# A change to a kernel

A Trainium2 kernel in raw Bass. Each change is traced through the code before it is run; then its result is given, and at the end why.

## The inputs

From the reference program:

~~~python
D_MODEL = 2048
BATCH = 1
SEQ = 256
DEPTH = 1
CONV_WIDTH = D_MODEL // 2
CONV_K = 3
HEAD_DIM = 128
ATTN_WIDTH = D_MODEL // 2
N_HEADS = ATTN_WIDTH // HEAD_DIM
D_FF = 4 * D_MODEL
BLOCK_Q = 128
EPS = 1e-6
SPLIT_SIZES = (CONV_WIDTH, CONV_WIDTH, CONV_WIDTH,
               ATTN_WIDTH, ATTN_WIDTH, ATTN_WIDTH,
               N_HEADS, D_MODEL, D_MODEL)
IN_COLS = sum(SPLIT_SIZES)
SPLIT_POINTS = tuple(int(v) for v in np.cumsum(SPLIT_SIZES)[:-1])
MIX_WIDTH = D_MODEL
ATTN_WIDTH_2 = MIX_WIDTH // 2
ATTN_HEADS = ATTN_WIDTH_2 // HEAD_DIM
POOL_WIDTH = MIX_WIDTH - ATTN_WIDTH_2
POOL_WINDOWS = (2, 4, 8, 16)
POOL_GROUPS = len(POOL_WINDOWS)
POOL_GROUP_WIDTH = POOL_WIDTH // POOL_GROUPS
IN_WIDTH = 3 * ATTN_WIDTH_2 + POOL_WIDTH
MOBA_BLOCK = 256
MOBA_TOPK = 3
Q_CHUNK = 64
REL_BUCKETS = 32
REL_MAX_DIST = 1024
D_FF_2 = 256 * ((8 * D_MODEL // 3 + 255) // 256)
CONV_WIDTH_2 = 3
NEG = -1e30
_drawn_inputs = setup_inputs
def setup_inputs(seed=0):
    out = dict(first_inputs(seed))
    for name, value in second_inputs(seed + 1).items():
        if name != "x":
            out[name + "_2"] = value
    return out
def setup_inputs(seed=0):
    import zlib
    import numpy as np
    out = dict(_drawn_inputs(seed))
    spreads = {}
    factors = {'b_gate': 8.0,
     'g_mlp': 3.001,
     'attn_norm_g_2': 4.535,
     'q_norm_g_2': 8.0,
     'k_norm_g_2': 8.0,
     'ffn_norm_g_2': 4.358,
     'conv_b_2': 8.0}
    for name, (base, spread) in spreads.items():
        noise = np.random.default_rng([zlib.crc32(name.encode()), seed]).standard_normal(out[name].shape)
        drawn = base * np.exp(spread * noise) if base else spread * noise
        out[name] = __import__('jax').numpy.asarray(drawn.astype(out[name].dtype))
    for name, factor in factors.items():
        out[name] = (out[name] * factor).astype(out[name].dtype)
    return out
~~~

## The kernel

This version passes the check below. Parts that the changes do not touch are left out, as marked.

~~~python
import concourse.bass as bass
from concourse import mybir
from contextlib import ExitStack
P = 128
T = 256
D = 2048
NKC = D // P
CW = 1024
FF2 = 5632
FT = FF2 // P
EPS = 1e-6
SCALE = 128.0 ** -0.5
NR = 5
NS = 5
AHEAD = NS - 1
UNIT = 1024
C_ID, C_J, C_TRI, C_ONE, C_M, C_IC = 0, 128, 256, 384, 512, 768
C_N = 832
class Queue:
    def __init__(self, sem):
        self.sem, self.n, self.prog, self.seen = sem, 0, [], {}
    def wait(self, deps):
        for d in deps:
            if d is None:
                continue
            if isinstance(d, list):
                self.wait(d)
                continue
            sem, value = d
            if self.seen.get(id(sem), 0) < value:
                self.seen[id(sem)] = value
                self.prog.append(("wait", sem, value))
    def do(self, method, *args, after=(), inc=True, chain=False, **kw):
        self.wait(after)
        if chain:
            self.wait([self.now])
        self.prog.append(("op", method, args, kw, (self.sem, 1) if inc else None))
        if inc:
            self.n += 1
        return self.now
    def dma(self, method, out, in_, sem, after=(), **kw):
        self.wait(after)
        self.prog.append(("op", method, (out, in_), kw, (sem, 16)))
    def step(self, method, *args, after=(), **kw):
        return self.do(method, *args, after=after, chain=True, **kw)
    @property
    def now(self):
        return (self.sem, self.n)
    def play(self, eng):
        for step in self.prog:
            if step[0] == "wait":
                eng.wait_ge(step[1], step[2])
            else:
                ins = step[1](*step[2], **step[3])
                if step[4]:
                    ins.then_inc(*step[4])
def build(nc, io):
    f32, f32r = mybir.dt.float32, mybir.dt.float32r
    ALU, AF, AX = mybir.AluOpType, mybir.ActivationFunctionType, mybir.AxisListType.X
    add, sub, mul, mx = ALU.add, ALU.subtract, ALU.mult, ALU.max
    ctx = ExitStack()
    with ctx:
        def sb(name, shape, dt=f32, c=ctx):
            return c.enter_context(nc.sbuf_tensor(name, shape, dt))
        def sem(name):
            return ctx.enter_context(nc.semaphore(name))
        RAW = sb("RAW", [P, NR, UNIT])
        WH = sb("WH", [P, NS, UNIT], f32r)
        WL = sb("WL", [P, NS, UNIT], f32r)
        XT = sb("XT", [P, 2, D])
        XHL = sb("XHL", [P, NKC, 2 * T], f32r)
        TA = sb("TA", [P, 4, T])
        TB = sb("TB", [P, 4, 272])
        TC = sb("TC", [P, 4, 272])
        PB = sb("PB", [P, 4, 384])
        PT = sb("PT", [P, 4, 384])
        VEC = sb("VEC", [P, 512])
        CONST = sb("CONST", [P, C_N])
        RB = sb("RB", [P, T])
        SM = sb("SM", [P, 128])
        NC = sb("NC", [P, 64])
        DG = sb("DG", [P, 2, P])
        SQ = sb("SQ", [P, 512])
        with ExitStack() as c:
            Q1 = sb("Q1", [P, 8, T], c=c)
            K1 = sb("K1", [P, 8, T], c=c)
            V1 = sb("V1", [P, 2, 1024], c=c)
            SEL = sb("SEL", [40, 8, P], f32r, c=c)
            CR = sb("CR", [40, T], f32r, c=c)
            LF2 = sb("LF2", [P, 2, 40], c=c)
            FTR = sb("FTR", [16, T], c=c)
        with ExitStack() as c:
            sb("QKpad", [P, 4096], c=c)
            OH = sb("OH", [32, 512], c=c)
            RELT = sb("RELT", [32, 8], c=c)
            ER = sb("ER", [8, 384], c=c)
            VR = sb("VR", [P, 4, P], c=c)
        with ExitStack() as c:
            sb("SQpad", [P, 2048], c=c)
            SQA = sb("SQA", [P, 4, T], c=c)
            SQB = sb("SQB", [P, 4, T], c=c)
        MHL = sb("MHL", [P, NKC, 2 * T], f32r)
        with ExitStack() as c:
            sb("QK2pad", [P, 4096], c=c)
            GF = sb("GF", [P, D], c=c)
        with ExitStack() as c:
            Q2 = sb("Q2", [P, 8, T], c=c)
            K2 = sb("K2", [P, 8, T], c=c)
            V2 = sb("V2", [P, 2, 1024], c=c)
            BIAS = sb("BIAS", [P, 8, T], c=c)
        AHL = sb("AHL", [P, 8, 2 * T], f32r)
        CHL = sb("CHL", [P, 8, 2 * T], f32r)
        PS = ctx.enter_context(nc.psum_tensor("PS", [P, 8, 512], f32))
        ERD = nc.dram_tensor("er_scratch", [8, 384], f32).ap()
        ID = CONST[:, C_ID:C_ID + P]
        ONE = CONST[:, C_ONE:C_ONE + P]
        M = CONST[:, C_M:C_M + T]
        s_raw = [sem(f"s_raw{i}") for i in range(NR)]
        s_x = [sem(f"s_x{i}") for i in range(5)]
        s_id, s_gm = sem("s_id"), sem("s_gm")
        s_vr = sem("s_vr")
        s_const = sem("s_const")
        s_rel = sem("s_rel")
        s_er = sem("s_er")
        s_wp = sem("s_wp")
        s_gf = sem("s_gf")
        s_out = [sem("s_out0"), sem("s_out1")]
        PE = Queue(sem("s_pe"))
        V = Queue(sem("s_dve"))
        A = Queue(sem("s_act"))
        SP = Queue(None)
        mm, tt, ts = nc.tensor.matmul, nc.vector.tensor_tensor, nc.vector.tensor_scalar
        stt = nc.vector.scalar_tensor_tensor
        act = nc.scalar.activation
        def over4(ap, n=4):
            return ap[:, None, :].to_broadcast([P, n, ap.shape[-1]])
        units = []
        w1 = io["w_in"][0]
        w2 = io["w_in_2"][0]
        made = {}
        def stream(w, row0, kcs, col0, ncols, per):
            key = (w.tensor.name, w.offset, row0, tuple(kcs), col0, ncols)
            if key not in made:
                made[key] = []
                for i in range(0, len(kcs), per):
                    r = row0 + kcs[i] * P
                    src = w[r:r + per * P, col0:col0 + ncols].rearrange("(k p) n -> p k n", p=P)
                    units.append((src, per, ncols))
                    made[key].append((len(units) - 1, kcs[i:i + per]))
            return made[key]
        def weight_order():
            k16, k8 = list(range(NKC)), list(range(8))
            def put(w, ks, col, row0=0):
                stream(w, row0, ks, col, 512, 2)
# ... lines 155 to 166 left out
            for g in range(4):
                put(io["w_mix_out"][0], k16, 512 * g)
            for seg in range(4):
                for g in range(4):
                    put(io["w_ff1"][0], k16, 2048 * seg + 512 * g)
                for g in range(4):
                    put(io["w_ff2"][0], k16, 512 * g, 2048 * seg)
            for c in (0, 1024, 512, 1536, 3072, 3584):
                put(w2, k16, c)
# ... lines 176 to 182 left out
            for what, si, g in FFN2:
                if what == "gate":
                    put(io["w_up_2"][0], k16, 512 * g)
                elif what == "val":
                    put(io["w_up_2"][0], k16, FF2 + 512 * g)
                else:
                    g0, g1 = SEGS[si]
                    put(io["w_down_2"][0], list(range(4 * (g1 - g0))), 512 * g, 512 * g0)
# ... lines 191 to 193 left out
        SEGS = ((0, 3), (3, 7), (7, 11))
# ... lines 195 to 203 left out
        WO_ORDER = [8, 9, 10, 11, 0, 1, 2, 3, 12, 13, 14, 15, 4, 5, 6, 7]
        POOL_AT = (8, 14)
# ... lines 206 to 208 left out
        def wview(buf, u):
            _, per, n = units[u]
            return buf[:, u % (NR if buf is RAW else NS), 0:per * n].rearrange("p (k n) -> p k n", k=per)
        def paired(u):
            return WH[:, u % NS, 0:NKC * 16].rearrange("p (k n) -> p k n", k=NKC)
        def load_to(u):
            while state["load"] <= min(u, len(units) - 1):
                i = state["load"]
                SP.dma(nc.sync.dma_start, wview(RAW, i), units[i][0], s_raw[i % NR], after=[raw_free.get(i - NR)])
                state["load"] += 1
        def split_to(u):
# ... lines 220 to 231 left out
        free = [[], []]
# ... lines 233 to 235 left out
        tk = {}
        def later(gen):
            pending.append(gen)
        def pump():
            if pending:
                try:
                    next(pending[0])
                except StopIteration:
                    pending.pop(0)
                    evac_done[0] = V.now
        def flush():
            while pending:
                pump()
        def need(key, d=None):
            d = tk if d is None else d
            while key not in d:
                assert pending, key
                pump()
            return d[key]
        def side():
            s = turn[0]
            while free[s] is None:
                assert pending
                pump()
            PE.wait([free[s]])
            free[s] = None
            return s, 4 * s
        def take():
            s, b = side()
            turn[0] ^= 1
            return s, b
        def feature_item(parts, src, tok, mid=(), small=False):
            s, b = side() if small else take()
            mid = dict(mid)
            for n, (u, kcs, banks, first, last) in enumerate(parts):
                split_to(u)
                PE.wait([split_done[u]])
                h, l = wview(WH, u), wview(WL, u)
                for k, kc in enumerate(kcs):
                    PE.wait([need(kc, tok)])
                    for j, bank in enumerate(banks):
                        st = first and k == 0
                        en = last and k == len(kcs) - 1
                        PE.do(mm, PS[:, b + bank, :], h[:, k, j * P:(j + 1) * P], src[:, kc, :],
                              start=st, stop=False, inc=False)
                        end = j == len(banks) - 1 and k == len(kcs) - 1
                        t = PE.do(mm, PS[:, b + bank, 0:T], l[:, k, j * P:(j + 1) * P], src[:, kc, 0:T],
                                  start=False, stop=en, inc=end)
                hl_free[u] = t
                split_to(u + AHEAD)
                pump()
                pump()
                if n in mid:
                    for fn in mid[n]:
                        fn()
            if not small:
                flush()
            return s, b, t
        def f_item():
            (u, kcs), = stream(w1, 0, ALLK, C0["f"], 8, 16)
            s, b = take()
            split_to(u)
            PE.wait([split_done[u]])
            for kc in kcs:
                t = PE.do(mm, PS[0:16, b, :], paired(u)[:, kc, :], XHL[:, kc, :], start=kc == 0, stop=kc == NKC - 1,
                          inc=kc == NKC - 1)
            hl_free[u] = t
            split_to(u + AHEAD)
            def rest():
                tk["ft"] = V.step(nc.vector.tensor_reduce, FTR[:], PS[0:16, b, :].rearrange("p (h t) -> p t h", h=2),
                                  AX, add, after=[t])
                free[s] = [tk["ft"]]
                yield
            later(rest())
        def wide(w, row0, kcs, col0):
            st = stream(w, row0, kcs, col0, 512, 2)
            return [(u, k, range(4), i == 0, i == len(st) - 1) for i, (u, k) in enumerate(st)]
        def token_item(units_, src, tok, n, mid=(), at=None):
            s, b = at or take()
            mid = dict(mid)
            total = sum(len(k) for _, k in units_)
            seen = 0
            for i, (u, kcs) in enumerate(units_):
                split_to(u)
                PE.wait([split_done[u]])
                h, l = wview(WH, u), wview(WL, u)
                for k, kc in enumerate(kcs):
                    PE.wait([need(kc, tok)])
                    seen += 1
                    for tb in range(2):
                        xh = src[:, kc, tb * P:(tb + 1) * P]
                        xl = src[:, kc, T + tb * P:T + (tb + 1) * P]
                        o = PS[:, b + tb, 0:n]
                        PE.do(mm, o, xh, h[:, k, :], start=seen == 1, stop=False, inc=False)
                        PE.do(mm, o, xh, l[:, k, :], start=False, stop=False, inc=False)
                        t = PE.do(mm, o, xl, h[:, k, :], start=False, stop=seen == total,
                                  inc=tb == 1 and k == len(kcs) - 1)
                hl_free[u] = t
                split_to(u + AHEAD)
                pump()
                pump()
                if i in mid:
                    for fn in mid[i]:
                        fn()
            flush()
            return s, b, t
        def fold(s, b, t):
            a = A.step(nc.scalar.copy, TA[:], PS[:, b:b + 4, T:2 * T], after=[t, evac_done[0]])
            v = V.step(tt, TA[:], TA[:], PS[:, b:b + 4, 0:T], add, after=[a])
            free[s] = [v]
            return v
        def fold_scaled(it, r, rt):
            v = fold(*it)
            yield
            v = V.step(tt, TA[:], TA[:], over4(r), mul, after=[v, rt])
            yield
            return v
        def split4(dst, c0, after, tok):
            a = A.step(act, dst[:, c0:c0 + 4, 0:T], TA[:], AF.Copy, after=after)
            v = V.step(tt, dst[:, c0:c0 + 4, T:2 * T], TA[:], dst[:, c0:c0 + 4, 0:T].bitcast(f32), sub, after=[a])
            for c in range(4):
                tok[c0 + c] = v
        def split_gain(dst, c, src, col, after):
            a = A.do(act, dst[:, c, 0:T], src, AF.Copy, scale=VEC[:, col:col + 1], after=after)
            return V.do(stt, dst[:, c, T:2 * T], src, VEC[:, col:col + 1], dst[:, c, 0:T].bitcast(f32), mul, sub,
                        after=[a])
        def rsqrt(dst, ms, tmp, t):
            a = A.step(act, dst, ms, AF.Ln, after=[t])
            a = A.step(act, dst, dst, AF.Exp, scale=-0.5, after=[a])
            v = V.step(tt, tmp, dst, dst, mul, after=[a])
            yield
            v = V.step(tt, tmp, tmp, ms, mul, after=[v])
            v = V.step(ts, tmp, tmp, -0.5, 1.5, mul, add, after=[v])
            yield
            return V.step(tt, dst, dst, tmp, mul, after=[v])
        SUM1, SUM2 = NC[:, 0:8], NC[:, 8:16]
        MS, MS2, TMP = NC[:, 16:18], NC[:, 18:20], NC[:, 20:22]
        R = {n: NC[:, 24 + 2 * i:26 + 2 * i] for i, n in enumerate(("r1", "r2", "rf", "r3", "r4"))}
        def squares(sums, g, n, t):
            for tb in range(2):
                a = A.step(act, SQ[:, 0:n], XT[:, tb, n * g:n * g + n], AF.Square,
                           accum_out=sums[:, 4 * tb + g:4 * tb + g + 1], after=[t])
            return a
        def mean_square(dst, sums, t, eps, k=4):
            v = V.step(nc.vector.tensor_reduce, dst, sums.rearrange("p (b g) -> p b g", b=2)[:, :, 0:k], AX, add,
                       after=[t])
            return V.step(ts, dst, dst, 1.0 / D, eps, mul, add, after=[v])
        def diagonal(key, t):
            for tb in range(2):
                v = V.step(ts, DG[:, tb, :], ID, R[key][:, tb:tb + 1], None, mul, after=[t, spread_read[0]])
            return v
        def norm_columns(key, skey, k=4):
            t = need(skey)
            def rest():
                v = mean_square(MS, SUM1, t, EPS, k)
                v = yield from rsqrt(R[key], MS, TMP, v)
                tk[key, "column"] = v
                tk[key, "diagonal"] = diagonal(key, v)
                yield
            later(rest())
        spread_read = [None]
        def spread_item(key):
            t = need((key, "diagonal"))
            s, b = side()
            PE.wait([t])
            for tb in range(2):
                e = PE.do(mm, PS[:, b, tb * P:(tb + 1) * P], ONE, DG[:, tb, :], start=True, stop=True, inc=tb == 1)
            spread_read[0] = e
            def rest():
                tk[key] = V.step(nc.vector.tensor_copy, RB[:], PS[:, b, 0:T], after=[e])
                free[s] = [tk[key]]
                yield
            later(rest())
        def split_bank(dst, c, ps, col, after, tok):
            a = [A.do(act, dst[:, c + i, 0:T], ps[:, T * i:T * i + T], AF.Copy, scale=VEC[:, col + i:col + i + 1],
                      after=after) for i in range(2)][-1]
            for i in range(2):
                tok[c + i] = V.do(stt, dst[:, c + i, T:2 * T], ps[:, T * i:T * i + T], VEC[:, col + i:col + i + 1],
                                  dst[:, c + i, 0:T].bitcast(f32), mul, sub, after=[a])
            return tok[c + 1]
        def turn_x_item(g, gain, tok):
            t = need(("x", g))
            s, b = side()
            PE.wait([t])
            for i in range(4):
                for tb in range(2):
                    o = (i % 2) * T + tb * P
                    e = PE.do(nc.tensor.transpose, PS[:, b + i // 2, o:o + P],
                              XT[:, tb, 512 * g + P * i:512 * g + P * i + P], ID, inc=i == 3 and tb == 1)
            def rest():
                for n in range(2):
                    c = 4 * g + 2 * n
                    v = split_bank(XHL, c, PS[:, b + n, :], gain + c, [e], tok)
                    yield
                free[s] = [v]
                tk["turned", g] = v
            later(rest())
        def v_evac(it, key, dst, col0, rc, extra=None):
            s, b, t = it
            for tb in range(2):
                a = A.do(act, dst[:, tb, col0:col0 + 512], PS[:, b + tb, :], AF.Copy, scale=R[rc][:, tb:tb + 1],
                         after=[t, tk[rc, "column"], extra])
            free[s] = [a]
            tk[key] = a
            yield
        def proj_evac(it, key, dst, c0, rkey, scale=1.0, extra=None):
            v = fold(*it)
            yield
            tk[key] = V.step(stt, dst[:, c0:c0 + 4, :], TA[:], scale, over4(RB[:]), mul, mul,
                             after=[v, tk[rkey], extra])
            yield
# ... lines 447 to 465 left out
        def turn_item(key, pkey):
            pt = need(pkey)
            s, b = side()
            PE.wait([pt])
            for h in range(4):
                for dst, src in ((0, 256), (128, 0), (256, 128)):
                    e = PE.do(nc.tensor.transpose, PS[:, b + h, dst:dst + P], PB[:, h, src:src + P], ID,
                              inc=h == 3 and dst == 256)
            pb_free[0] = e
            def rest():
                a = A.step(nc.scalar.copy, PT[:], PS[:, b:b + 4, 0:384], after=[e, pt_free[0]])
                free[s] = [a]
                tk[key] = a
                yield
            later(rest())
        def pv_item(h0, vv, dst, keys, tok):
            after = [need(k) for k in keys]
            s, b = side()
            PE.wait([after])
            for h in range(4):
                c = (h0 + h) * P
                PE.do(mm, PS[:, b + h, 0:T], vv[:, 0, c:c + P], PT[:, h, 0:T], start=True, stop=False, inc=False)
                e = PE.do(mm, PS[:, b + h, P:T], vv[:, 1, c:c + P], PT[:, h, T:384], start=False, stop=True,
                          inc=h == 3)
            pt_free[0] = e
            def rest():
                a = A.step(act, dst[:, h0:h0 + 4, 0:T], PS[:, b:b + 4, 0:T], AF.Copy, after=[e])
                v = V.step(tt, dst[:, h0:h0 + 4, T:2 * T], PS[:, b:b + 4, 0:T],
                           dst[:, h0:h0 + 4, 0:T].bitcast(f32), sub, after=[a])
                free[s] = [v]
                for h in range(4):
                    tok[h0 + h] = v
                yield
            later(rest())
        def residual_evac(it, g, key=None, scaled=None):
            s, b, t = it
            x4 = XT[:, :, 512 * g:512 * g + 512]
            if scaled:
                for tb in range(2):
                    v = V.step(stt, XT[:, tb, 512 * g:512 * g + 512], XT[:, tb, 512 * g:512 * g + 512],
                               R[scaled][:, tb:tb + 1], PS[:, b + tb, :], mul, add,
                               after=[t, tk[scaled, "column"]])
            else:
                v = V.step(tt, x4, x4, PS[:, b:b + 2, :], add, after=[t])
            free[s] = [v]
            tk["x", g] = v
            yield
# ... lines 513 to 516 left out
        xd = io["x"][0].rearrange("(t p) n -> p t n", p=P)
        A.dma(nc.scalar.dma_start, CONST[:, 0:P], io["const"][:, 0:P], s_id)
        A.dma(nc.scalar.dma_start, VR[0:16, 0, :], io["g_mix"].rearrange("a (r c) -> (a r) c", c=P), s_gm)
        x_piece = [0, 1, 2, 2, 3, 3, 4, 4]
        for i, (c0, c1) in enumerate(((0, 256), (256, 512), (512, 1024), (1024, 1536), (1536, 2048))):
            SP.dma(nc.sync.dma_start, XT[:, :, c0:c1], xd[:, :, c0:c1], s_x[i])
        load_to(NR - 1)
        SP.dma(nc.sync.dma_start, CONST[:, P:C_N], io["const"][:, P:C_N], s_const)
        def table(name):
            A.prog.append(("op", nc.scalar.preload_act_table_set, (name,), {}, None))
        LN_EXP, LN, SIG = "natural_log_exp_and_others", "natural_log", "sigmoid_and_others"
        G_MIX, G_MLP, G_FIN, G_AT2, G_FF2, B_GATE, P_SC, Q_G, K_G = 0, 16, 32, 48, 64, 80, 112, 120, 121
        CONV1, CB2 = 128, 152
        def cw2(j, t):
            n = j * 88 + t
            return 256 + n if n < 256 else 240 + n - 256
        def rows(ap):
            return ap.rearrange("a (r c) -> (a r) c", c=P)
        c2 = rows(io["conv_w_2"][0])
        loads = [(16, rows(io["g_mlp"])), (32, io["g_final"].rearrange("(r c) -> r c", c=P)),
# ... lines 537 to 540 left out
        for at, src in loads:
            r = at % P
            SP.dma(nc.sync.dma_start, VR[r:r + src.shape[0], at // P, :], src, s_vr)
        vr_t = (s_vr, 16 * len(loads))
        table(LN_EXP)
        SP.dma(nc.sync.dma_start, SM[:, 64:72], io["b_f"].to_broadcast([P, 8]), s_rel)
        SP.dma(nc.sync.dma_start, RELT[:], io["rel_bias_2"].rearrange("h b -> b h"), s_rel,
              allow_slow_non_contiguous=True)
        SP.dma(nc.sync.dma_start, OH[:], io["onehot"], s_rel)
        rel_t = (s_rel, 48)
        def vec_item():
            s, b = side()
            PE.wait([(s_const, 16), vr_t])
            for g, n in enumerate((122, 120, 128, 128)):
                t = PE.do(nc.tensor.transpose, PS[:, b, g * P:g * P + n], VR[0:n, g, :], ID[0:n, 0:n], inc=g == 3)
            V.step(nc.vector.tensor_copy, VEC[:, 16:122], PS[:, b, 16:122], after=[t])
            V.step(nc.vector.tensor_copy, VEC[:, 128:248], PS[:, b, 128:248])
            v = V.step(nc.vector.tensor_copy, VEC[:, 256:512], PS[:, b, 256:512])
            free[s] = [v]
        ALLK = list(range(NKC))
        K8 = list(range(8))
        xtok = {}
        pend = []
        PE.wait([(s_id, 16)])
        for u in range(8):
            if u == 1:
                PE.wait([(s_gm, 16)])
                t = PE.do(nc.tensor.transpose, PS[:, 7, 0:16], VR[0:16, 0, :], ID[0:16, 0:16])
                gm_t = V.do(nc.vector.tensor_copy, VEC[:, 0:16], PS[:, 7, 0:16], after=[t])
            PE.wait([(s_x[x_piece[u]], 16), gm_t if u == 7 else None])
            for c in range(2):
                for tb in range(2):
                    e = PE.do(nc.tensor.transpose, PS[:, u, c * T + tb * P:c * T + (tb + 1) * P],
                              XT[:, tb, (2 * u + c) * P:(2 * u + c + 1) * P], ID, inc=c == 1 and tb == 1)
            pend.append(e)
        first = wide(w1, 0, ALLK, C0["q"])
        for u in range(8):
            v = split_bank(XHL, 2 * u, PS[:, u, :], G_MIX + 2 * u, [pend[u], gm_t], xtok)
            free[u // 4] = [v]
            if u < NS:
                split_to(u)
        def first_squares():
            for g in range(4):
                tk["sum", 0] = squares(SUM1, g, 512, (s_x[4], 16))
                yield
            tk["sum"] = tk["sum", 0]
        later(first_squares())
        def w1_item(name, half=0, mid=()):
            return feature_item(wide(w1, 0, ALLK, C0[name] + 512 * half), XHL, xtok, mid)
        def rel_item():
            s, b = side()
            PE.wait([rel_t])
            e = PE.do(mm, PS[0:8, b, 0:384], RELT[:], OH[:, 0:384], start=True, stop=True)
            v = V.step(nc.vector.tensor_copy, ER[:], PS[0:8, b, 0:384], after=[e])
            free[s] = [v]
            A.dma(nc.scalar.dma_start, ERD, ER[:], s_er, after=[v])
        er_t = (s_er, 16)
        it = feature_item(first, XHL, xtok, {4: [lambda: norm_columns("r1", "sum")], 7: [lambda: spread_item("r1")]})
        later(proj_evac(it, "q0", Q1, 0, "r1", SCALE))
        it = w1_item("k", 0, {2: [vec_item], 3: [rel_item]})
        later(proj_evac(it, "k0", K1, 0, "r1"))
        V.step(tt, SEL[:], ID[0:40, 0:8, None].to_broadcast([40, 8, P]), ID[0:40, 32:40, None].to_broadcast([40, 8, P]),
               add, after=[(s_id, 16)])
        V.step(tt, SM[0:16, 88:96], ID[0:16, 0:8], ID[0:16, 8:16], add)
        lf_zero = V.step(nc.vector.memset, LF2[:], 0.0)
        f_item()
        Z, AB, MN = SM[:, 40:56], SM[:, 72:88], SM[:, 24:40]
        def log_f_item():
            t = need("ft")
            s, b = side()
            PE.wait([t, lf_zero])
            for tb in range(2):
                e = PE.do(mm, PS[:, b, 8 * tb:8 * tb + 8], FTR[:, tb * P:(tb + 1) * P], SM[0:16, 88:96],
                          start=True, stop=True, inc=tb == 1)
            def rest():
                for tb in range(2):
                    v = V.step(stt, Z[:, 8 * tb:8 * tb + 8], PS[:, b, 8 * tb:8 * tb + 8], R["r1"][:, tb:tb + 1],
                               SM[:, 64:72], mul, add, after=[e, tk["r1", "column"], rel_t])
                free[s] = [v]
                v = V.step(ts, AB, Z, -1.0, None, mul, after=[v])
                v = V.step(tt, AB, AB, Z, mx, after=[v])
                a = A.step(act, AB, AB, AF.Exp, scale=-1.0, after=[v])
                table(LN)
                a = A.step(act, AB, AB, AF.Ln, bias=ONE[:, 0:1], after=[a, (s_const, 16)])
                table(LN_EXP)
                v = V.step(ts, MN, Z, 0.0, None, ALU.min, after=[v])
                yield
                for c in (0, 32):
                    tk["lf"] = V.step(tt, LF2[:, :, c:c + 8], MN.rearrange("p (a h) -> p a h", a=2),
                                      AB.rearrange("p (a h) -> p a h", a=2), sub, after=[v, a])
                yield
            later(rest())
        TRI = CONST[:, C_TRI:C_TRI + P]
        TRI1 = CONST[:, C_TRI:C_TRI + 2 * P]
        def running_item():
            t = need("lf")
            s, b = side()
            PE.wait([t])
            PE.do(mm, PS[:, b, 0:8], TRI, LF2[:, 0, 0:8], start=True, stop=True, inc=False)
            PE.do(mm, PS[:, b, 8:16], ONE, LF2[:, 0, 0:8], start=True, stop=False, inc=False)
            PE.do(mm, PS[:, b, 8:16], TRI, LF2[:, 1, 0:8], start=False, stop=True, inc=False)
            PE.do(mm, PS[0:40, b + 1, 0:T], LF2[:, 0, :], TRI1, start=True, stop=False, inc=False)
            e = PE.do(mm, PS[0:40, b + 1, P:T], LF2[:, 1, :], TRI, start=False, stop=True)
            def rest():
                tk["cq"] = V.step(nc.vector.tensor_copy, SM[:, 40:56], PS[:, b, 0:16], after=[e])
                a = A.step(act, CR[:], PS[0:40, b + 1, 0:T], AF.Copy, scale=-1.0, after=[e])
                tk["cr"] = V.step(stt, CR[32:40, :], PS[32:40, b + 1, 0:T], -1.0, CR[32:40, :].bitcast(f32), mul, sub,
                                  after=[a])
                free[s] = [tk["cr"]]
                yield
            later(rest())
        it = token_item(stream(w1, 0, ALLK, C0["v"], 512, 2), XHL, xtok, 512, {3: [log_f_item], 6: [running_item]})
        later(v_evac(it, "v0", V1, 0, "r1", er_t))
        def taps(src, dst, t, cols, bias):
            for i in range(4):
                w = [VEC[:, c:c + 1] for c in cols[i]]
                if bias is None:
                    a = A.do(act, dst[:, i, :], src[:, i, 2:258], AF.Copy, scale=w[2], after=[t])
                else:
                    a = A.do(act, dst[:, i, :], src[:, i, 2:258], AF.Identity, scale=w[2],
                             bias=VEC[:, bias[i]:bias[i] + 1], after=[t])
            yield
            out = []
            for i in range(4):
                out.append(V.do(stt, dst[:, i, :], src[:, i, 1:257], VEC[:, cols[i][1]:cols[i][1] + 1], dst[:, i, :],
                                mul, add, after=[a]))
            yield
            for i in range(4):
                v = V.do(stt, dst[:, i, :], src[:, i, 0:256], VEC[:, cols[i][0]:cols[i][0] + 1], dst[:, i, :],
                         mul, add, after=[out[i]])
            yield
            return v
        def cc_evac(it):
            v = fold(*it)
            yield
            V.step(tt, TB[:, :, 0:T], TA[:], over4(RB[:]), mul, after=[v])
            yield
        def cv_evac(it, g):
            v = yield from fold_scaled(it, RB[:], tk["r1"])
            v = V.step(tt, TC[:, :, 2:258], TA[:], TB[:, :, 0:T], mul, after=[v])
            yield
            tk["y", g] = yield from taps(TC, TB[:, :, 0:T], v,
                                         [[CONV1 + 8 * j + 4 * g + i for j in range(3)] for i in range(4)], None)
        def cb_evac(it, g):
            v = yield from fold_scaled(it, RB[:], tk["r1"])
            v = V.step(tt, TA[:], TA[:], TB[:, :, 0:T], mul, after=[v, tk["y", g]])
            yield
            split4(CHL, 4 * g, [v], ctok)
        def qk1_item(h0, keys, pkey):
            after = [need(k) for k in keys]
            s, b = side()
            PE.wait([after])
            for h in range(4):
                H = h0 + h
                bk = b + h
                PE.do(mm, PS[:, bk, 0:T], Q1[:, H, P:T], K1[:, H, :], start=True, stop=False, inc=False)
                PE.do(mm, PS[:, bk, 0:T], SEL[:, H, :], CR[:], start=False, stop=True, inc=False)
                PE.do(mm, PS[:, bk, T:384], Q1[:, H, 0:P], K1[:, H, 0:P], start=True, stop=False, inc=False)
                e = PE.do(mm, PS[:, bk, T:384], SEL[:, H, :], CR[:, 0:P], start=False, stop=True, inc=h == 3)
            def rest():
                for h in range(4):
                    H = h0 + h
                    V.do(stt, PB[:, h, 0:T], PS[:, b + h, 0:T], SM[:, 48 + H:49 + H], M, add, add,
                         after=[e, tk["cq"], pb_free[0], V.now])
                    v = V.do(stt, PB[:, h, T:384], PS[:, b + h, T:384], SM[:, 40 + H:41 + H], M[:, P:T], add, add)
                free[s] = [v]
                yield
                yield from softmax(pkey, v)
            later(rest())
        V.step(nc.vector.memset, TC[:, :, 0:2], 0.0)
        atok, ctok, mtok = {}, {}, {}
        def attention1(half, n):
            h0 = 4 * half
            q, k, p, pt, v = (f"{x}{half}" for x in ("q", "k", "p", "pt", "v"))
            return ({n: [lambda: qk1_item(h0, [q, k, "cr", "cq"], p)]}, {6: [lambda: turn_item(pt, p)]},
                    {4: [lambda: pv_item(h0, V1, AHL, [pt, v], atok)]})
        m = attention1(0, 6)
        it = w1_item("cc", 0, m[0])
        later(cc_evac(it))
        it = w1_item("cv", 0, m[1])
        later(cv_evac(it, 0))
        it = w1_item("cb", 0, m[2])
        later(cb_evac(it, 0))
        it = w1_item("q", 1)
        later(proj_evac(it, "q1", Q1, 4, "r1", SCALE))
        it = w1_item("k", 1)
        later(proj_evac(it, "k1", K1, 4, "r1"))
        it = token_item(stream(w1, 0, ALLK, C0["v"] + 512, 512, 2), XHL, xtok, 512)
        later(v_evac(it, "v1", V1, 512, "r1"))
        m = attention1(1, 5)
        it = w1_item("cc", 1, m[0])
        later(cc_evac(it))
        it = w1_item("cv", 1, m[1])
        later(cv_evac(it, 1))
        it = w1_item("cb", 1, m[2])
        later(cb_evac(it, 1))
        def gate_evac(it, g, half, dst):
            v = yield from fold_scaled(it, RB[:], tk["r1"])
            for i in range(4):
                c = B_GATE + 16 * half + 4 * g + i
                tk["gate", half] = A.do(act, dst[:, i, 0:T], TA[:, i, :], AF.Sigmoid, bias=VEC[:, c:c + 1], after=[v])
            yield
        def conv_evac(it):
            v = fold(*it)
            yield
            V.step(tt, TB[:, :, 0:T], TB[:, :, 0:T], TA[:], mul, after=[v, tk["gate", 0]])
            yield
        def attn_evac(it, g):
            v = fold(*it)
            yield
            v = V.step(tt, TA[:], TA[:], TC[:, :, 0:T], mul, after=[v, tk["gate", 1]])
            yield
            v = V.step(tt, TA[:], TA[:], TB[:, :, 0:T], add, after=[v])
            yield
            split4(MHL, 4 * g, [v], mtok)
# ... lines 756 to 764 left out
            it = feature_item(wide(io["w_attn_out"][0], 0, K8, 512 * g), AHL, atok)
            later(attn_evac(it, g))
        table(LN_EXP)
        branches_t = it[2]
        xtok = {}
        for g in range(4):
            mid = {3: [lambda: turn_x_item(g - 1, G_MLP, xtok)]} if g else {}
            it = token_item(stream(io["w_mix_out"][0], 0, ALLK, 512 * g, 512, 2), MHL, mtok, 512, mid)
            later(residual_evac(it, g, "sum"))
        def ff_evac(it, g, r, tok):
            v = yield from fold_scaled(it, RB[:], tk[r])
            v = V.step(stt, TA[:], TA[:], 0.0, TA[:], mx, mul, after=[v])
            yield
            split4(MHL, 4 * g, [v], tok)
        def final_evac(it, g):
            s, b, t = it
            x4 = XT[:, :, 512 * g:512 * g + 512]
            v = V.step(tt, x4, x4, PS[:, b:b + 2, :], add, after=[t])
            free[s] = [v]
            yield
            a = squares(SUM1, g, 512, v)
            yield
            v = V.step(tt, x4, x4, GF[:, None, 512 * g:512 * g + 512].to_broadcast([P, 2, 512]), mul,
                       after=[a, (s_gf, 16)])
            tk["x", g] = v
            yield
            tk["sum"] = squares(SUM2, g, 512, v)
            if g == 3:
                tk["both sums"] = tk["sum"]
            yield
        def bias_item():
            s, b = side()
            PE.wait([(s_wp, 16)])
            for h in range(8):
                e = PE.do(mm, PS[:, b + h // 2, (h % 2) * T:(h % 2 + 1) * T], CONST[:, C_J:C_J + P], K2[:, h, :],
                          start=True, stop=True, inc=h == 7)
            def rest():
                tk["bias"] = V.step(tt, BIAS[:], PS[:, b:b + 4, :].rearrange("p a (h t) -> p (a h) t", h=2),
                                    over4(M, 8), add, after=[e])
                free[s] = [tk["bias"]]
                yield
            later(rest())
        nxt = {}
        for seg in range(4):
            utok = {}
            for g in range(4):
                if seg == 1 and g == 0:
                    SP.dma(nc.sync.dma_start, K2[:], bass.AP(ERD.tensor, ERD.offset, [[1, P], [384, 8], [1, T]]), s_wp,
                           after=[er_t, branches_t])
                    SP.dma(nc.sync.dma_start, GF[:], io["g_final"].rearrange("(a n) -> a n", a=1).to_broadcast([P, D]),
                           s_gf)
                mid = {2: [lambda: turn_x_item(3, G_MLP, xtok)], 4: [lambda: norm_columns("r2", "sum")],
                       6: [lambda: spread_item("r2")]} if seg == 0 and g == 0 else {}
                it = feature_item(wide(io["w_ff1"][0], 0, ALLK, 2048 * seg + 512 * g), XHL, xtok, mid)
                later(ff_evac(it, g, "r2", utok))
            for g in range(4):
                mid = {5: [bias_item]} if seg == 1 and g == 0 else {}
                if seg == 3 and g:
                    mid = {5: [lambda: turn_x_item(g - 1, G_AT2, nxt)]}
                it = token_item(stream(io["w_ff2"][0], 2048 * seg, ALLK, 512 * g, 512, 2), MHL, utok, 512, mid)
                later(final_evac(it, g) if seg == 3 else residual_evac(it, g))
        xtok = nxt
        def w2_item(col, mid=()):
            return feature_item(wide(w2, 0, ALLK, col), XHL, xtok, mid)
        TQ = TB[:].rearrange("p a b -> p (a b)")[:, 0:1024].rearrange("p (a b) -> p a b", a=4)
        eps_t = V.step(nc.vector.memset, SM[:, 2:3], EPS)
        def norm2_columns():
            t = need("both sums")
            def rest():
                v = mean_square(MS, SUM1, t, EPS)
                v2 = mean_square(MS2, SUM2, t, 0.0)
                tk["rf", "column"] = v = yield from rsqrt(R["rf"], MS, TMP, v)
                v = V.step(tt, MS2, MS2, R["rf"], mul, after=[v, v2])
                v = V.step(tt, MS2, MS2, R["rf"], mul, after=[v])
                v = V.step(ts, MS2, MS2, EPS, None, add, after=[v])
                yield
                v = yield from rsqrt(R["r3"], MS2, TMP, v)
                v = V.step(tt, R["r3"], R["r3"], R["rf"], mul, after=[v])
                tk["r3", "column"] = v
                tk["r3", "diagonal"] = diagonal("r3", v)
                yield
            later(rest())
        def qk_evac(it, key, dst, c0, sq, extra=None):
            yield from proj_evac(it, key, dst, c0, "r3", extra=extra)
            tk[key, "sq"] = A.step(act, sq[:], dst[:, c0:c0 + 4, :], AF.Square, after=[tk[key], extra])
            yield
        def head_norm(key, sq, dst, c0, gcol):
            t = need((key, "sq"))
            s, b = side()
            PE.wait([t])
            for h in range(4):
                e = PE.do(mm, PS[:, b + h // 2, (h % 2) * T:(h % 2 + 1) * T], ONE, sq[:, h, :], start=True, stop=True,
                          inc=h == 3)
            tk[key, "free"] = e
            def rest():
                ps = PS[:, b:b + 2, :]
                r, tmp = (x[:].rearrange("p (a h) t -> p a (h t)", a=2) for x in (TA, TQ))
                a = A.step(act, r, ps, AF.Ln, scale=1.0 / P, bias=SM[:, 2:3], after=[e, evac_done[0], eps_t])
                a = A.step(act, r, r, AF.Exp, scale=-0.5, after=[a])
                a = A.step(act, tmp, r, AF.Square, after=[a])
                yield
                v = V.step(stt, tmp, ps, P * EPS, tmp, add, mul, after=[a])
                free[s] = [v]
                v = V.step(ts, tmp, tmp, -0.5 / P, 1.5, mul, add, after=[v])
                yield
                v = V.step(tt, TA[:], TA[:], TQ[:], mul, after=[v])
                yield
                tk[key, "n"] = V.step(stt, dst[:, c0:c0 + 4, :], dst[:, c0:c0 + 4, :], VEC[:, gcol:gcol + 1], TA[:],
                                      mul, mul, after=[v])
                yield
            later(rest())
        def qk2_item(h0, keys, pkey):
            after = [need(k) for k in keys]
            s, b = side()
            PE.wait([after])
            for h in range(4):
                H = h0 + h
                PE.do(mm, PS[:, b + h, 0:T], Q2[:, H, P:T], K2[:, H, :], start=True, stop=True, inc=False)
                e = PE.do(mm, PS[:, b + h, T:384], Q2[:, H, 0:P], K2[:, H, 0:P], start=True, stop=True, inc=h == 3)
            def rest():
                V.step(stt, PB[:, :, 0:T], PS[:, b:b + 4, 0:T], SCALE, BIAS[:, h0:h0 + 4, :], mul, add,
                       after=[e, tk["bias"], pb_free[0]])
                v = V.do(stt, PB[:, :, T:384], PS[:, b:b + 4, T:384], SCALE, BIAS[:, h0:h0 + 4, P:T], mul, add)
                free[s] = [v]
                yield
                yield from softmax(pkey, v)
            later(rest())
        def pool_evac(it, i):
            v = fold(*it)
            yield
            v = V.step(tt, TC[:, :, 16:272], TA[:], over4(RB[:]), mul, after=[v, tk["r3"]])
            A.step(nc.scalar.copy, TA[:], TC[:, :, 16:272], after=[v])
            copied = A.now
            V.do(nc.vector.memset, TB[:, :, 0:16], 0.0)
            V.do(nc.vector.memset, TC[:, :, 0:16], 0.0)
            v = V.step(tt, TB[:, :, 16:272], TC[:, :, 16:272], TC[:, :, 15:271], add, after=[v])
            yield
            if i == 0:
                v = V.step(tt, TC[:, 2:4, 16:272], TB[:, 2:4, 16:272], TB[:, 2:4, 14:270], add, after=[v, copied])
                sums = ((0, TB, 2), (2, TC, 4))
            else:
                v = V.step(tt, TC[:, :, 16:272], TB[:, :, 16:272], TB[:, :, 14:270], add, after=[v, copied])
                yield
                v = V.step(tt, TB[:, :, 16:272], TC[:, :, 16:272], TC[:, :, 12:268], add, after=[v])
                yield
                v = V.step(tt, TC[:, 2:4, 16:272], TB[:, 2:4, 16:272], TB[:, 2:4, 8:264], add, after=[v])
                sums = ((0, TB, 8), (2, TC, 16))
            yield
            for j, buf, w in sums:
                k = {2: 0, 4: 1, 8: 2, 16: 3}[w]
                ic = CONST[:, C_IC + 16 * k:C_IC + 16 * k + 16]
                o = TA[:, j:j + 2, :]
                x1 = V.step(tt, buf[:, j:j + 2, 16:32], buf[:, j:j + 2, 16:32], over4(ic, 2), mul, after=[v])
                V.step(stt, o[:, :, 16:T], buf[:, j:j + 2, 32:272], 1.0 / w, o[:, :, 16:T], mul, sub,
                       after=[v, copied])
                x2 = V.step(tt, o[:, :, 0:16], buf[:, j:j + 2, 16:32], o[:, :, 0:16], sub, after=[x1])
                yield
            split4(MHL, 8 + 4 * i, [x2], ptok)
        def pool_parts(i):
            parts = []
            for g in (2 * i, 2 * i + 1):
                (u, _), = stream(io["pool_w_2"][0][g], 0, [0, 1], 0, 256, 2)
                n = g % 2
                parts.append((u, [8 + 2 * g, 9 + 2 * g], [2 * n, 2 * n + 1], True, True))
            return parts
        def pooled(it, i):
            v = fold(*it)
            yield
            for j in range(4):
                t = split_gain(MHL, 8 + 4 * i + j, TA[:, j, :], P_SC + 4 * i + j, [v])
                mtok[8 + 4 * i + j] = t
            yield
        def qk_norm(key, sq, dst, c0, gcol):
            return lambda: head_norm(key, sq, dst, c0, gcol)
        mtok, ptok = {}, {}
        it = w2_item(0, {2: [lambda: turn_x_item(3, G_AT2, nxt)], 4: [norm2_columns], 6: [lambda: spread_item("r3")]})
        later(qk_evac(it, "Q0", Q2, 0, SQA))
        it = w2_item(1024, {5: [qk_norm("Q0", SQA, Q2, 0, Q_G)]})
        later(qk_evac(it, "K0", K2, 0, SQB, tk["bias"]))
        it = w2_item(512, {5: [qk_norm("K0", SQB, K2, 0, K_G)]})
        later(qk_evac(it, "Q1", Q2, 4, SQA, tk["Q0", "free"]))
        it = w2_item(1536, {5: [lambda: qk2_item(0, [("Q0", "n"), ("K0", "n")], "P0")]})
        later(qk_evac(it, "K1", K2, 4, SQB, tk["K0", "free"]))
        it = w2_item(3072, {3: [qk_norm("Q1", SQA, Q2, 4, Q_G)], 6: [lambda: turn_item("PT0", "P0")]})
        later(pool_evac(it, 0))
        it = w2_item(3584, {4: [qk_norm("K1", SQB, K2, 4, K_G)]})
        later(pool_evac(it, 1))
        def pool_item(i):
            later(pooled(feature_item(pool_parts(i), MHL, ptok, small=True), i))
        def v2_item(i, mid):
            col = 2048 + 512 * i
            at = POOL_AT[i]
            return token_item(stream(w2, 0, ALLK[:at], col, 512, 2) + stream(w2, 0, ALLK[at:], col, 512, 2), XHL,
                              xtok, 512, {**mid, at // 2 - 1: [lambda: pool_item(i)]})
        it = v2_item(0, {})
        later(v_evac(it, "V0", V2, 0, "r3"))
        it = v2_item(1, {1: [lambda: qk2_item(4, [("Q1", "n"), ("K1", "n")], "P1")],
                         4: [lambda: pv_item(0, V2, MHL, ["PT0", "V0"], mtok)]})
# ... lines 963 to 971 left out
        def up_taps(it, tile0, dst):
            v = fold(*it)
            yield
            v = V.step(tt, TC[:, :, 2:258], TA[:], over4(RB[:]), mul, after=[v, tk["r4"]])
            yield
            return (yield from taps(TC, dst, v, [[cw2(j, tile0 + i) for j in range(3)] for i in range(4)],
                                    [CB2 + tile0 + i for i in range(4)]))
        def gate2_evac(it, g):
            if g == 0:
                V.step(nc.vector.memset, TC[:, :, 0:2], 0.0)
            v = yield from up_taps(it, 4 * g, TB[:, :, 0:T])
            a = A.step(act, TA[:], TB[:, :, 0:T], AF.Sigmoid, after=[v])
            tk["silu"] = V.step(tt, TB[:, :, 0:T], TB[:, :, 0:T], TA[:], mul, after=[a])
            yield
        def val2_evac(it, g, c0, tok):
            v = yield from up_taps(it, FT + 4 * g, TA[:])
            v = V.step(tt, TA[:], TA[:], TB[:, :, 0:T], mul, after=[v, tk["silu"]])
            yield
            split4(MHL, c0, [v], tok)
        def out_evac(it, g):
            s, b, t = it
            for tb, (q, eng) in enumerate(((A, nc.scalar), (SP, nc.sync))):
                o = XT[:, tb, 512 * g:512 * g + 512]
                v = V.step(tt, o, o, PS[:, b + tb, :], add, after=[t])
                q.dma(eng.dma_start, io["out"][0][tb * P:(tb + 1) * P, 512 * g:512 * g + 512], o, s_out[tb], after=[v])
            free[s] = [v]
            yield
# ... lines 999 to 1016 left out
        assert len(units) == n_units == state["split"]
        SP.wait([(s_out[0], 64), (s_out[1], 64), er_t])
        block = ctx.enter_context(nc.Block())
        @block.sync
        def _(eng):
            SP.play(eng)
        @block.scalar
        def _(eng):
            A.play(eng)
        @block.vector
        def _(eng):
            V.play(eng)
        @block.tensor
        def _(eng):
            PE.play(eng)
_INS = ["x", "g_mix", "w_in", "b_f", "b_gate", "conv_w", "w_conv_out", "w_attn_out", "w_mix_out", "g_mlp", "w_ff1",
# ... lines 1033 to 1054 left out
def kernel(**inputs):
# ... lines 1056 to 1063 left out
    for n, a in src.items():
        arrays[f"in_{n}"] = a
        io[n] = nc.dram_tensor(f"in_{n}", a.shape, _mybir.dt.from_np(a.dtype), kind="ExternalInput").ap()
    io["out"] = nc.dram_tensor("out_y", (1, T, D), _mybir.dt.float32, kind="ExternalOutput").ap()
# ... lines 1068 to 1071 left out
~~~

## The check

Each version is built for the chip and then run in the instruction-level simulator with its race detector on. The run must end, and the outputs must be finite and agree with the reference within bounds. A version can fail by a data race, a semaphore race, a deadlock, NaN or inf, wrong values, a read of memory that it has not written, or a refusal by the build. The simulator fills memory that was never written with NaN and refuses most reads of bytes that still belong to an earlier tile. The race detector takes semaphore waits and drains, with what follows from them, as order. Queue order serves between TensorE's matmuls and transposes, except in the row-tile case below; on another engine it does not order a compute instruction's write after an earlier compute instruction's read, whatever the distance. It also counts as data races, when nothing orders them, two engines on one PSUM bank and 32-partition quadrant, reads included; two matmuls from different row tiles of one tiling mode into one bank and quadrant; and two Pool instructions in which different Q7 cores both read or both write the same 16 partitions, the cores being counted from each operand's start partition. A wait on an engine's compute instruction covers its earlier compute instructions. Most reads of SBUF or PSUM bytes last written under another tensor's name are refused, padding included.

## Change 1, to the kernel above

~~~diff
--- before.py
+++ after.py
@@ -86,7 +86,7 @@
             K1 = sb("K1", [P, 8, T], c=c)
             V1 = sb("V1", [P, 2, 1024], c=c)
             SEL = sb("SEL", [40, 8, P], f32r, c=c)
-            CR = sb("CR", [40, T], f32r, c=c)
+            CR = sb("CR", [40, 384], f32r, c=c)
             LF2 = sb("LF2", [P, 2, 40], c=c)
             FTR = sb("FTR", [16, T], c=c)
         with ExitStack() as c:
@@ -643,9 +643,10 @@
             e = PE.do(mm, PS[0:40, b + 1, P:T], LF2[:, 1, :], TRI, start=False, stop=True)
             def rest():
                 tk["cq"] = V.step(nc.vector.tensor_copy, SM[:, 40:56], PS[:, b, 0:16], after=[e])
-                a = A.step(act, CR[:], PS[0:40, b + 1, 0:T], AF.Copy, scale=-1.0, after=[e])
-                tk["cr"] = V.step(stt, CR[32:40, :], PS[32:40, b + 1, 0:T], -1.0, CR[32:40, :].bitcast(f32), mul, sub,
-                                  after=[a])
+                for c, n in ((0, T), (T, P)):
+                    a = A.do(act, CR[:, c:c + n], PS[0:40, b + 1, 0:n], AF.Copy, scale=-1.0, after=[e])
+                    tk["cr"] = V.do(stt, CR[32:40, c:c + n], PS[32:40, b + 1, 0:n], -1.0,
+                                    CR[32:40, c:c + n].bitcast(f32), mul, sub, after=[a])
                 free[s] = [tk["cr"]]
                 yield
             later(rest())
@@ -691,12 +692,11 @@
             s, b = side()
             PE.wait([after])
             for h in range(4):
+                PE.do(mm, PS[:, b + h, 0:384], SEL[:, h0 + h, :], CR[:], start=True, stop=False, inc=False)
+            for h in range(4):
                 H = h0 + h
-                bk = b + h
-                PE.do(mm, PS[:, bk, 0:T], Q1[:, H, P:T], K1[:, H, :], start=True, stop=False, inc=False)
-                PE.do(mm, PS[:, bk, 0:T], SEL[:, H, :], CR[:], start=False, stop=True, inc=False)
-                PE.do(mm, PS[:, bk, T:384], Q1[:, H, 0:P], K1[:, H, 0:P], start=True, stop=False, inc=False)
-                e = PE.do(mm, PS[:, bk, T:384], SEL[:, H, :], CR[:, 0:P], start=False, stop=True, inc=h == 3)
+                PE.do(mm, PS[:, b + h, 0:T], Q1[:, H, P:T], K1[:, H, :], start=False, stop=True, inc=False)
+                e = PE.do(mm, PS[:, b + h, T:384], Q1[:, H, 0:P], K1[:, H, 0:P], start=False, stop=True, inc=h == 3)
             def rest():
                 for h in range(4):
                     H = h0 + h
@@ -792,25 +792,13 @@
             if g == 3:
                 tk["both sums"] = tk["sum"]
             yield
-        def bias_item():
-            s, b = side()
-            PE.wait([(s_wp, 16)])
-            for h in range(8):
-                e = PE.do(mm, PS[:, b + h // 2, (h % 2) * T:(h % 2 + 1) * T], CONST[:, C_J:C_J + P], K2[:, h, :],
-                          start=True, stop=True, inc=h == 7)
-            def rest():
-                tk["bias"] = V.step(tt, BIAS[:], PS[:, b:b + 4, :].rearrange("p a (h t) -> p (a h) t", h=2),
-                                    over4(M, 8), add, after=[e])
-                free[s] = [tk["bias"]]
-                yield
-            later(rest())
         nxt = {}
         for seg in range(4):
             utok = {}
             for g in range(4):
                 if seg == 1 and g == 0:
-                    SP.dma(nc.sync.dma_start, K2[:], bass.AP(ERD.tensor, ERD.offset, [[1, P], [384, 8], [1, T]]), s_wp,
-                           after=[er_t, branches_t])
+                    SP.dma(nc.sync.dma_start, BIAS[:], bass.AP(ERD.tensor, ERD.offset + P - 1, [[-1, P], [384, 8], [1, T]]),
+                           s_wp, after=[er_t, branches_t])
                     SP.dma(nc.sync.dma_start, GF[:], io["g_final"].rearrange("(a n) -> a n", a=1).to_broadcast([P, D]),
                            s_gf)
                 mid = {2: [lambda: turn_x_item(3, G_MLP, xtok)], 4: [lambda: norm_columns("r2", "sum")],
@@ -818,7 +806,9 @@
                 it = feature_item(wide(io["w_ff1"][0], 0, ALLK, 2048 * seg + 512 * g), XHL, xtok, mid)
                 later(ff_evac(it, g, "r2", utok))
             for g in range(4):
-                mid = {5: [bias_item]} if seg == 1 and g == 0 else {}
+                if seg == 2 and g == 0:
+                    tk["bias"] = V.step(tt, BIAS[:], BIAS[:], over4(M, 8), add, after=[(s_wp, 16)])
+                mid = {}
                 if seg == 3 and g:
                     mid = {5: [lambda: turn_x_item(g - 1, G_AT2, nxt)]}
                 it = token_item(stream(io["w_ff2"][0], 2048 * seg, ALLK, 512 * g, 512, 2), MHL, utok, 512, mid)
~~~

### Trace

1. The diff, in order.
 - Hunk 1 widens `CR` from [40, 256] to [40, 384], inside the first nested stack.
 - Hunk 2 (`running_item`) replaces one ACT copy and one DVE `stt` by a two-trip loop over (c, n) = (0, 256), (256, 128). It touches `CR` and PSUM bank b+1, and changes `A.step`/`V.step` to `A.do`/`V.do`.
 - Hunk 3 (`qk1_item`) puts the SEL·CR matmul first, 384 columns wide, in banks b..b+3. The two Q·K matmuls then follow with `start=False`.
 - Hunk 4 removes `bias_item`, which used four PSUM banks, `CONST` J and `K2`.
 - Hunk 5 points the `s_wp` DMA at `BIAS` with offset P-1 and a first step of -1.
 - Hunk 6 adds M to `BIAS` in place on DVE at seg 2, g 0.

2. Hunk 1, placement. The first stack holds, in floats per partition, Q1 2048, K1 2048, V1 2048, SEL 1024, CR 384, LF2 80 and FTR 256. That is 7888 floats, or 31552 bytes. `MHL` starts at the same base and takes 16·512 = 8192 floats, or 32768 bytes. The growth of 512 bytes stays under `MHL`, so the peak does not rise. The second stack ends at 4096 + 512 + 8 + 384 + 512 = 5512, below the end of V1 at 6144, so it does not meet the shifted LF2 and FTR. Closed.

3. Hunk 2, values. Trip 1 writes `CR[:, 0:256]` = -PS[0:40, b+1, 0:256]. Trip 2 writes `CR[:, 256:384]` from columns 0:128, a copy of the first 128. The `stt` on rows 32:40 gives -PS minus the rounded value, the low part, for each piece. Both DVE operands start at partition 32. The numbers are as intended.

4. Hunk 2, order between ACT and DVE. The queues come out as follows.
 - ACT: wait e; act#1, inc s_act to a1; act#2, inc to a2. For act#2, `after=[e]` adds no wait, because `seen` already holds e. `A.do` has no chain, so there is not even a wait on a1.
 - DVE: the copy to `SM[:, 40:56]` from bank b; wait a1; stt#1; wait a2; stt#2.

 Can act#2 overlap stt#1? act#2 reads `PS[0:40, b + 1, 0:128]`, which is bank b+1, partitions 0-39, so quadrants 0 and 1. stt#1 reads `PS[32:40, b + 1, 0:256]`, which is bank b+1, quadrant 1. stt#1 waits only for a1. act#2 waits for nothing from DVE. No semaphore path runs from a2 to stt#1, nor from stt#1 to act#2.

5. Does that pair count? The Trainium skill's PSUM page says that two engines on one bank and 32-partition quadrant collide even when both only read, ScalarE against VectorE included, and that the hardware does not arbitrate. The check counts reads as well. The old code had a single ACT read, and its DVE read waited for it, so the pair was ordered. The new loop puts a second ACT read of the same bank and quadrant beside the first DVE read with nothing between them. In timing the two also become ready together, since act#2 follows act#1 directly and stt#1 starts on a1.

6. Could another wait in between order them? `split_bank` is a comparison: it emits both ACT copies, takes the last token (`[-1]`), and lets DVE start only after it. Here each DVE step takes its own trip's token. A pump cannot insert a wait, because `rest()` has no yield inside the loop. The finding stands: an unordered PSUM access pair.

7. Hunk 2, remaining order. On SBUF, act#2 writes `CR[:, 256:384]` while stt#1 writes `CR[32:40, 0:256]`, so the bytes are disjoint. stt#2 waits a2, and tk["cr"] is DVE's last count, covering both pieces. `free[s]` set to it therefore covers ACT's reads too. The `cq` copy reads bank b, not b+1. These close.

8. Hunk 3. Each bank b+h gets one `start=True` matmul over 384 columns, which clears the bank's bits and sets those columns. By the bank's bits alone, the Q·K matmuls then add into 0:256 and 256:384, all columns already set. 384 fp32 columns are 1536 bytes, within one bank. The second piece uses `CR[:, 256:384]`, equal to the old `CR[:, 0:128]`. PE waits for the "cr" key through `keys`. The last matmul, at h = 3, carries the increment, and DVE waits for e. The old order's second `start=True` within the bank is gone.

9. Hunks 4 and 5, values. The old bias was J applied to K2[p, h, t] = ER[h, p+t]. If J reverses partitions, the result is ER[h, 127-p+t]. The new DMA reads offset 127 - p + 384h + t, which is the same. At p = 127, h = 0, t = 0 the index is 0; at p = 0, h = 7, t = 255 it is 127 + 2688 + 255 = 3070, inside 3072. The Trainium skill does not say whether a DMA's DRAM side takes a negative step, so a little doubt remains there.

10. Hunk 5, overlay. After `MHL`, `BIAS` lies at 6144..8192 floats, the upper half of `CHL` (4096..8192). The DMA waits `branches_t`, the last attention-branch matmul, and PE's earlier `CHL` reads precede it. `GF` covers 4096..6144 and does not touch `BIAS`. `K2` is now first written by the "K0" evacuation, long after the `AHL` reads that DVE's PE waits cover.

11. Hunk 6. `V.step(tt, BIAS[:], BIAS[:], over4(M, 8), ...)` waits (s_wp, 16). The DMA was emitted one segment earlier on SP, and its own waits refer to work emitted before it, so no cycle forms. tk["bias"] exists before `qk_evac("K0", ...)` and `qk2_item` use it. Both inputs start at partition 0. Removing `bias_item` drops only a `side()` use and its own wait and release. Closed.

12. Weighing. The placement and the bias values hold up, with slight doubt on the negative DRAM step. The pair of act#2 and stt#1 on bank b+1, quadrant 1, has no ordering on any schedule, and it comes in `running_item`, early in the kernel. The forecast is a data race reported as a PSUM bank conflict between ACT and DVE.

Verdict before the run: it fails with a data race (chance of passing: 4 in 100).

### Result

The version was refused by the build.

~~~text
ValueError: I-667: neuron-cc cannot compile the DMA traced at kernel.py:54. Its source access pattern on er_scratch is [[-1, 128], [384, 8], [1, 256]] ([step, count] in elements, after Bass reshaped it to match the other side), starting at element 127. Dim 0 has a step of -1, and only a later dim may step backwards through DRAM. Issue one DMA for each step of dim 0, or copy in forward order and reorder afterwards (a matmul with a flipped identity reverses the partitions of finite values).
  line 1059, in kernel: r = _run(nc, [arrays], core_ids=[0])
~~~

## Why change 1 failed

Another version passed the same check. Against the failing version (the hunks that bear on the fault; one other is left out):

~~~diff
--- before.py
+++ after.py
@@ -111,7 +111,7 @@
         AHL = sb("AHL", [P, 8, 2 * T], f32r)
         CHL = sb("CHL", [P, 8, 2 * T], f32r)
         PS = ctx.enter_context(nc.psum_tensor("PS", [P, 8, 512], f32))
-        ERD = nc.dram_tensor("er_scratch", [8, 384], f32).ap()
+        ERD = nc.dram_tensor("er_scratch", [P, 8, 384], f32).ap()
         ID = CONST[:, C_ID:C_ID + P]
         ONE = CONST[:, C_ONE:C_ONE + P]
         M = CONST[:, C_M:C_M + T]
@@ -593,7 +593,7 @@
             e = PE.do(mm, PS[0:8, b, 0:384], RELT[:], OH[:, 0:384], start=True, stop=True)
             v = V.step(nc.vector.tensor_copy, ER[:], PS[0:8, b, 0:384], after=[e])
             free[s] = [v]
-            A.dma(nc.scalar.dma_start, ERD, ER[:], s_er, after=[v])
+            A.dma(nc.scalar.dma_start, ERD.rearrange("p h n -> h p n"), ER[:, None, :].to_broadcast([8, P, 384]), s_er, after=[v])
         er_t = (s_er, 16)
         it = feature_item(first, XHL, xtok, {4: [lambda: norm_columns("r1", "sum")], 7: [lambda: spread_item("r1")]})
         later(proj_evac(it, "q0", Q1, 0, "r1", SCALE))
@@ -643,8 +643,10 @@
             e = PE.do(mm, PS[0:40, b + 1, P:T], LF2[:, 1, :], TRI, start=False, stop=True)
             def rest():
                 tk["cq"] = V.step(nc.vector.tensor_copy, SM[:, 40:56], PS[:, b, 0:16], after=[e])
-                for c, n in ((0, T), (T, P)):
+                both = ((0, T), (T, P))
+                for c, n in both:
                     a = A.do(act, CR[:, c:c + n], PS[0:40, b + 1, 0:n], AF.Copy, scale=-1.0, after=[e])
+                for c, n in both:
                     tk["cr"] = V.do(stt, CR[32:40, c:c + n], PS[32:40, b + 1, 0:n], -1.0,
                                     CR[32:40, c:c + n].bitcast(f32), mul, sub, after=[a])
                 free[s] = [tk["cr"]]
@@ -797,7 +799,7 @@
             utok = {}
             for g in range(4):
                 if seg == 1 and g == 0:
-                    SP.dma(nc.sync.dma_start, BIAS[:], bass.AP(ERD.tensor, ERD.offset + P - 1, [[-1, P], [384, 8], [1, T]]),
+                    SP.dma(nc.sync.dma_start, BIAS[:], bass.AP(ERD.tensor, ERD.offset + P - 1, [[8 * 384 - 1, P], [384, 8], [1, T]]),
                            s_wp, after=[er_t, branches_t])
                     SP.dma(nc.sync.dma_start, GF[:], io["g_final"].rearrange("(a n) -> a n", a=1).to_broadcast([P, D]),
                            s_gf)
~~~

The refusal falls on the new load of `BIAS`: `bass.AP(ERD.tensor, ERD.offset + P - 1, [[-1, P], [384, 8], [1, T]])`. With P = 128 and T = 256 this is the printed pattern [[-1, 128], [384, 8], [1, 256]] starting at element 127. Partition p is meant to read element 127 - p + 384h + t. The indices run from 0 to 3070 of 3072, so bounds are not the trouble. The deciding rule comes from the message: dim 0 may not have a step of -1, and only a later dim may step backwards through DRAM. The line number in the message points into `play`, but the source name and pattern single out this load.

The repair gives every partition its own copy. `er_scratch` becomes [P, 8, 384], 3072 elements per p, and the store writes `ER[:, None, :].to_broadcast([8, P, 384])` into `ERD.rearrange("p h n -> h p n")`. The load then steps `8 * 384 - 1` = 3071. Element 127 + 3071p equals 3072p + (127 - p), so the address climbs while the offset inside each copy falls. The last element read is 127 + 3071·127 + 2688 + 255 = 393087, below 393216. The same bias values arrive with a positive step, so this cures the fault.

On a chip. The build refuses this version, so no program exists and nothing reaches a chip.

The trace in hindsight. Step 9 met the fatal operand and let it go. It checked the values and bounds correctly and left "a little doubt" about the negative step; step 12 shrank that to "slight doubt". The assumption left unchecked was that a descending partition dim lowers like any other. The code gave a warning: the removed load used `[[1, P], [384, 8], [1, T]]` into `K2`, and `bias_item` then multiplied by `CONST[:, C_J:C_J + P]`. By step 9's own reading of J, a whole matmul stage did the reversal that the new DMA claimed for free. That does not prove the rule, but it made legality the main question of hunk 5.

The ranking also erred: a build refusal precedes any race report. The race of steps 4 to 6, the second ACT copy against the first `stt` on bank b+1, was not run. The passing version does not have it: both copies are queued first, and every `stt` waits on the last `a`.

To carry over. When a change replaces a partition-reversing matmul by a DMA from DRAM, check the sign of the access pattern's dim 0 step before its values: this build refuses -1 there, while per-partition copies allow a positive step.
